# A change to a kernel

A Trainium2 kernel in raw Bass. Each change is traced through the code before it is run; then its result is given, and at the end why.

## The inputs

From the reference program:

~~~python
D_MODEL = 1024
BATCH = 1
SEQ = 1024
DEPTH = 2
HEAD_DIM = 64
BRANCH_WIDTH = D_MODEL
A_Q_HEADS = BRANCH_WIDTH // HEAD_DIM
A_KV_HEADS = 2
A_WINDOW = 128
B_Q_HEADS = BRANCH_WIDTH // HEAD_DIM
B_KV_HEADS = 4
B_PAIRS = ((128, 1), (512, 4), (2048, 16))
N_GROUPS = len(B_PAIRS)
BLOCK = 128
ROT_DIM = HEAD_DIM // 4
ROPE_THETA = 500000.0
EPS = 1e-6
N_MIXERS = 2
N_A = (DEPTH + 1) // 2
N_B = DEPTH // 2
A_COLS = (A_Q_HEADS + 2 * A_KV_HEADS) * HEAD_DIM + BRANCH_WIDTH
B_GROUP_COLS = (B_Q_HEADS + 2 * B_KV_HEADS) * HEAD_DIM
B_COLS = N_GROUPS * B_GROUP_COLS + BRANCH_WIDTH
SCALE = HEAD_DIM ** -0.5
GRID_W = 64
CTX_LEN = 256
N_HEADS = 8
KV_HEADS = 2
GROUP = N_HEADS // KV_HEADS
HEAD_DIM_2 = D_MODEL // N_HEADS
Q_DIM = N_HEADS * HEAD_DIM_2
KV_DIM = KV_HEADS * HEAD_DIM_2
AXIS_DIM = HEAD_DIM_2 // 2
AXIS_PAIRS = AXIS_DIM // 2
ROPE_THETA_2 = 10000.0
Q_BLOCK = 128
ATTN_SCALE = 1.0 / math.sqrt(HEAD_DIM_2)
POOL_WINDOWS = (2, 4, 8, 16)
D_FF = 2816
CONV_W = 3
def setup_inputs(seed=0):
    out = dict(first_inputs(seed))
    for name, value in second_inputs(seed + 1).items():
        if name != "x":
            out[name + "_2"] = value
    return out
def setup_inputs(seed=0):
    import zlib
    import numpy as np
    out = dict(_drawn_inputs(seed))
    spreads = {}
    factors = {'norm_a': 8.0,
     'q_gain_a': 8.0,
     'k_gain_a': 8.0,
     'sinks_a': 8.0,
     'norm_b': 8.0,
     'q_gain_b': 8.0,
     'k_gain_b': 8.0,
     'g_pre_mix_2': 30.28,
     'g_post_ffn_2': 23.6,
     'g_q_2': 64.0,
     'g_k_2': 64.0,
     'b_pool_2': 200.0,
     'pool_scale_2': 200.0,
     'conv_b_2': 200.0,
     'c_2': 2.736,
     'ctx_2': 8.0,
     'c_ctx_2': 8.0,
     'b_mod_2': 8.0,
     'g_post_mix_2': 50.023,
     'g_pre_ffn_2': 8.0,
     'w_qkv_2': 8.0,
     'w_o_2': 8.0,
     'w_pool_2': 8.0,
     'w_up_2': 2.721,
     'conv_w_2': 2.99,
     'w_down_2': 2.721}
    for name, (base, spread) in spreads.items():
        noise = np.random.default_rng([zlib.crc32(name.encode()), seed]).standard_normal(out[name].shape)
        drawn = base * np.exp(spread * noise) if base else spread * noise
        out[name] = __import__('jax').numpy.asarray(drawn.astype(out[name].dtype))
    for name, factor in factors.items():
        out[name] = (out[name] * factor).astype(out[name].dtype)
    return out
~~~

## The kernel

This version passes the check below. Parts that the changes do not touch are left out, as marked.

~~~python
from contextlib import ExitStack
import numpy as np
import concourse.bass as bass
from concourse import mybir
F32 = mybir.dt.float32
F32R = mybir.dt.float32r
ALU = mybir.AluOpType
ACT = mybir.ActivationFunctionType
AX_X = mybir.AxisListType.X
P = 128
D = 1024
KT = D // P
TILES = 8
EPS = 1e-6
HD = 64
# ... lines 16 to 20 left out
HALF = 8
# ... lines 22 to 29 left out
class Count:
    made = []
    def __init__(self, nc, ctx, name):
        self.sem, self.base = ctx.enter_context(nc.semaphore(name)), 0
        Count.made.append(self)
    def at(self, n):
        return self.base + n
    def passed(self, n):
        self.base += n
class Core:
    def __init__(self, nc, ctx):
        self.nc, self.ctx, self.n = nc, ctx, 0
# ... lines 42 to 44 left out
        self.raw2 = Count(nc, ctx, "raw2")
        self.raw3 = Count(nc, ctx, "raw3")
        self.split = Count(nc, ctx, "split")
        self.split_used = Count(nc, ctx, "split_used")
# ... lines 49 to 54 left out
        self.rstd = Count(nc, ctx, "rstd")
# ... lines 56 to 59 left out
        self.hi_done = Count(nc, ctx, "hi_done")
        self.lo_done = Count(nc, ctx, "lo_done")
# ... lines 62 to 64 left out
        self.links_pool = Count(nc, ctx, "links_pool")
# ... lines 66 to 79 left out
        self.values = Count(nc, ctx, "values")
# ... lines 81 to 98 left out
        self.expo = Count(nc, ctx, "expo")
# ... lines 100 to 164 left out
        self.beside0 = Count(nc, ctx, "beside0")
# ... lines 166 to 179 left out
        self.values_high = Count(nc, ctx, "values_high")
        self.values_low = Count(nc, ctx, "values_low")
        self.first_query = Count(nc, ctx, "first_query")
        self.one_over = Count(nc, ctx, "one_over")
        self.unit_raw = Count(nc, ctx, "unit_raw")
        self.unit_high = Count(nc, ctx, "unit_high")
        self.gate_stored = Count(nc, ctx, "gate_stored")
    def mark(self):
        return [c.base for c in Count.made]
    def enter(self, mark):
        for c, base in zip(Count.made, mark):
            c.base = base
    def sb(self, stack, name, shape, dt=F32):
        self.n += 1
# ... lines 194 to 196 left out
class Weights:
    RING = 4
    HALVES = 2
    def __init__(self, core, st, w, chunk0=0, at=None):
        self.core, self.w, self.chunk0, self.cw = core, w, chunk0, w.shape[3]
        if at is None:
            self.raw = core.sb(st, "w_raw", [P, self.HALVES, KT // self.HALVES, self.cw])
            self.hi = core.sb(st, "w_hi", [P, self.RING, self.cw], F32R)
            self.lo = core.sb(st, "w_lo", [P, self.RING, self.cw], F32R)
        else:
# ... lines 207 to 209 left out
            self.hi = place(f"w_hi_{core.n}", [P, self.RING, self.cw], F32R, offset=at + KT * row)
            self.lo = place(f"w_lo_{core.n}", [P, self.RING, self.cw], F32R, offset=at + (KT + self.RING) * row)
    def load(self, sp, c, h):
        KH = KT // self.HALVES
        sp.dma_start(self.raw[:, h], self.w[self.chunk0 + c, :, h * KH:(h + 1) * KH, :])\
          .then_inc((self.core.raw0, self.core.raw1)[h].sem, 16)
    def split(self, pool, c, k, raws=0, highs=0):
        core, KH = self.core, KT // self.HALVES
        h, s = k // KH, k % self.RING
        if k % KH == 0:
            landed = (core.raw0, core.raw1)[h]
            pool.wait_ge(landed.sem, landed.at(raws + 16 * (c + 1)))
            pool.nop(nofuse=True)
        pool.tensor_copy(self.hi[:, s], self.raw[:, h, k % KH]).then_inc(core.high.sem, 1)
        pool.wait_ge(core.high.sem, core.high.at(highs + c * KT + k + 1))
        pool.nop(nofuse=True)
        pool.tensor_tensor(self.lo[:, s], self.raw[:, h, k % KH], self.hi[:, s].bitcast(F32), ALU.subtract)\
# ... lines 227 to 230 left out
    def split_one(self, pool, k):
        core = self.core
        pool.wait_ge(core.raw0.sem, core.raw0.at(16))
        pool.nop(nofuse=True)
        raw, hi, lo = (x.rearrange("p o n -> p (o n)") for x in
                       (self.raw[:, 0, bass.ds(k, 1)], self.hi[:, bass.ds(k, 1)], self.lo[:, bass.ds(k, 1)]))
        pool.tensor_copy(hi, raw).then_inc(core.high.sem, 1)
        pool.wait_ge(core.high.sem, core.high.at(k + 1))
        pool.nop(nofuse=True)
        pool.tensor_tensor(lo, raw, hi.bitcast(F32), ALU.subtract).then_inc(core.split.sem, 1)
    def first_splits(self, pool, done=0):
        for k in range(done, self.RING):
            self.split(pool, 0, k)
def mixer_out(core, T, unsplit, old, weights, X, modulation, context):
    nc, (t_hi, t_lo), ps = core.nc, T, core.ps
    KH, CHUNKS, RING = KT // weights.HALVES, 2, weights.RING
    EARLY = 10
    modulation.SLOTS = 2
    with ExitStack() as st:
        modulation.buffers(st)
        assert nc.sbuf_base <= context.at
        with nc.Block() as block:
# ... lines 253 to 278 left out
            def _(pool):
                for n in range(RING, CHUNKS * KT):
# ... lines 281 to 283 left out
                    else:
                        pool.wait_ge(core.split_used.sem, core.split_used.at(before * (KT - 1) + at + 1))
# ... lines 286 to 292 left out
            def _(act):
                for k in range(KT):
                    act.activation(t_hi[:, k], unsplit[:, k], ACT.Copy).then_inc(core.hi_done.sem, 1)
# ... lines 296 to 303 left out
            def _(dve):
# ... lines 305 to 309 left out
                for k in range(KT):
                    dve.wait_ge(core.hi_done.sem, core.hi_done.at(k + 1))
                    dve.tensor_tensor(t_lo[:, k], unsplit[:, k], t_hi[:, k].bitcast(F32), ALU.subtract).then_inc(core.lo_done.sem, 1)
# ... lines 313 to 331 left out
            def _(pe):
                def high_products(m, k, s):
                    a = plain_tokens(t_hi, k, m)
                    nc.tensor.matmul(ps[:, m, :], a, weights.hi[:, s], start=(k == 0), stop=False)
                    nc.tensor.matmul(ps[:, m, :], a, weights.lo[:, s], start=False, stop=False)
                for c in range(CHUNKS):
                    for k in range(KT):
                        s = k % RING
                        pe.wait_ge(core.split.sem, core.split.at(c * KT + k + 1))
                        if c == 0 and k == 0:
                            pe.wait_ge(core.hi_done.sem, core.hi_done.at(1))
                            for m in range(TILES):
                                high_products(m, 0, 0)
                        if c == 0:
                            pe.wait_ge(core.lo_done.sem, core.lo_done.at(k + 1))
# ... lines 347 to 370 left out
def plain_tokens(t, k, m):
    return t[:, k, m * P:(m + 1) * P]
# ... lines 373 to 376 left out
    at = (i % 4) * 2 * P + i // 4
# ... lines 378 to 380 left out
        self.core, self.source = core, source
    def buffers(self, st, tiles):
        core = self.core
        self.tiles = tiles
        self.junk = core.sb(st, "squares", [P, 2, D])
        self.ss = core.sb(st, "sum_sq", [P, 2])
        self.rs = core.sb(st, "rstd", [P, 2])
# ... lines 388 to 392 left out
        core = self.core
# ... lines 394 to 398 left out
        core, ss, rs = self.core, self.ss[:, s:s + 1], self.rs[:, s:s + 1]
# ... lines 400 to 410 left out
        core = self.core
# ... lines 412 to 415 left out
    def passed(self):
        core = self.core
        core.sq.passed(self.tiles)
        core.rstd.passed(self.tiles + 2)
        core.links_pool.passed(self.tiles)
def turn(core, tiles, stage, T=None, scale=None, shift=None, plain=None, ahead=None, kept=None):
# ... lines 422 to 425 left out
        tmp = core.sb(st, "columns", [P, 2, KT, P])
# ... lines 427 to 524 left out
        self.tiles = tiles
# ... lines 526 to 533 left out
    def passed(self):
        pass
QUAD = 4
# ... lines 537 to 539 left out
class Group:
    def __init__(self, dilation, first, prev, gain, rotary, masks, drams, result=None, earlier=None, gate=None, sink=None, row_factors=None):
# ... lines 542 to 544 left out
        self.gain, self.rotary, self.masks, self.sink = gain, rotary, masks, sink
# ... lines 546 to 557 left out
    def columns(self, out, u, t):
# ... lines 559 to 564 left out
        self.core, self.w, self.raw = core, w, raw
        self.hi, self.lo = units[:, 0, 0], units[:, 0, 1]
# ... lines 567 to 569 left out
        core = self.core
# ... lines 571 to 574 left out
        core = self.core
# ... lines 576 to 578 left out
    def passed(self):
        self.core.unit_raw.passed(16)
        self.core.unit_high.passed(KT)
def mixer(core, T, w, groups, masks, columns, unit_tiles, ahead=None, by_fours=None):
    nc, (t_hi, t_lo) = core.nc, T
# ... lines 584 to 602 left out
    with ExitStack() as st:
# ... lines 604 to 606 left out
        sq = core.sb(st, "squares", [P, QK])
# ... lines 608 to 618 left out
        G = core.sb(st, "gate_rows", [P, 2, QUAD * HD])
# ... lines 620 to 655 left out
                    def at(stage, t=t, i=i):
                        lag = LAG[stage]
                        if isinstance(i, int) and not 0 <= i - lag < ITEMS:
                            return None
                        group = cur if t >= lag else before
                        if group is None:
                            return None
                        return At(i - lag, (t - lag) % TILES, group, u if t >= lag else u - 1)
# ... lines 664 to 690 left out
        with nc.Block() as block:
            @block.sync
            def _(sp):
                KH = KT // 2
# ... lines 695 to 744 left out
            def _(pool):
# ... lines 746 to 752 left out
                def step(pool, at, t, i, u, more):
# ... lines 754 to 798 left out
                    if a:
# ... lines 800 to 807 left out
                        rstd = rs[:, a.par, 0:a.heads]
# ... lines 809 to 825 left out
            def _(pe):
                def project_part(a, t, ks):
                    for k in ks:
# ... lines 829 to 836 left out
                        hi, lo = tokens(a, k, t)
# ... lines 838 to 930 left out
            def _(act):
# ... lines 932 to 935 left out
                def step(act, at, t, i, u, more):
# ... lines 937 to 947 left out
                    if a:
# ... lines 949 to 951 left out
                        for h in range(a.heads):
                            act.activation(scaled[:, h * HD:(h + 1) * HD], z[:, a.q, h * HD:(h + 1) * HD], ACT.Copy,
                                           scale=rs[:, a.par, h:h + 1]).then_inc(core.normed.sem, 1)
# ... lines 955 to 1167 left out
def latent_attention(core, q, columns, first, rotary, kT_hi, kT_lo, v, v_low, ahead, first_columns, columns_of_first_head):
# ... lines 1169 to 1178 left out
    with ExitStack() as st:
        qs, scaled, gain, qsum, qrs = first.rows, first.scaled, first.gain[:], first.sums, first.roots
        squares = core.sb(st, "query_squares", [P, D])
# ... lines 1182 to 1194 left out
        with nc.Block() as block:
# ... lines 1196 to 1220 left out
            def _(pe):
# ... lines 1222 to 1256 left out
                def out(pe, p, j, half):
# ... lines 1258 to 1264 left out
                    for kt in HALF_KEYS[half]:
                        hi, lo = (x[:, kt, kv * HD2:(kv + 1) * HD2] for x in (v_hi, v_low))
# ... lines 1267 to 1474 left out
        self.core = core
# ... lines 1476 to 1497 left out
class FeedForward:
# ... lines 1499 to 1503 left out
        self.core, self.combined, self.y, self.w_up, self.w_down = core, combined, y, w_up, w_down
# ... lines 1505 to 1510 left out
        self.hi = [place("up_high_even", [P, 7, 4, P], F32R, base + HI0_AT), place("up_high_odd", [P, 7, 4, P], F32R, base + HI1_AT)]
        self.lo = [place("up_low_even", [P, 7, 4, P], F32R, base + LO0_AT), place("up_low_odd", [P, 7, 4, P], F32R, x_at + 4 * RKB)]
# ... lines 1513 to 1521 left out
        last = place("hidden_last", [P, 2, 512], F32R, base + LAST_AT + 2 * RKB)
# ... lines 1523 to 1545 left out
        core, combined, cv, stored, final = self.core, self.combined, self.cv, self.stored, self.final
# ... lines 1547 to 1580 left out
        core = self.core
# ... lines 1582 to 1587 left out
        core = self.core
# ... lines 1589 to 1595 left out
        core = self.core
# ... lines 1597 to 1602 left out
        core = self.core
# ... lines 1604 to 1614 left out
        core = self.core
# ... lines 1616 to 1623 left out
        core = self.core
# ... lines 1625 to 1633 left out
        core = self.core
# ... lines 1635 to 1639 left out
        core, gate, val, cv, bank, final, high = self.core, self.gate, self.val, self.cv, self.bank, self.final, self.high
# ... lines 1641 to 1698 left out
        core = self.core
# ... lines 1700 to 1704 left out
        core = self.core
# ... lines 1706 to 1719 left out
        core, gate, val, cv, bank, final = self.core, self.gate, self.val, self.cv, self.bank, self.final
# ... lines 1721 to 1792 left out
    def first_half(self, pe, n):
        core = self.core
# ... lines 1795 to 1798 left out
        core, nc, final = self.core, self.core.nc, self.final
# ... lines 1800 to 1855 left out
    def passed(self):
        core = self.core
        for c, n in ((core.raw0, 16 * FT), (core.up_hi, 3 * FT), (core.up_lo, 3 * FT), (core.weight_sums, 4 * FT), (core.products, 7 * FT),
                     (core.parts_act, 3 * FT), (core.parts_dve, 5 * FT), (core.gate_mid, FT), (core.gate_used, 2 * FT), (core.expo, FT),
                     (core.hidden, FT), (core.stored0, 8 * FT), (core.stored1, 8 * FT), (core.raw2, 32 * FT), (core.raw3, 32 * FT),
                     (core.down_hi, 4 * FT), (core.down_lo, 4 * FT), (core.up_used, 2 * (FT - 1) - 1), (core.acc, 16),
                     (core.acc_used_act, 4 if self.tail.TAKES_SUMS else 8), (core.acc_used_dve, 4 if self.tail.TAKES_SUMS else 8)):
            c.passed(n)
class OutWeights:
    def __init__(self, core, base, w):
        self.core, self.w = core, w
        core.n += 1
        at = core.nc.alloc_sbuf_tensor_at
# ... lines 1869 to 1880 left out
    def split(self, pool, c, k):
        core, n = self.core, c * KT + k
        if k % 4 == 0:
            landed = (core.raw0, core.raw1)[k // 4]
# ... lines 1885 to 1893 left out
class OutProjection:
    SLOTS = TILES + 2
    SPLIT_EARLY = KT // 2
    def __init__(self, core, base, X, kept, factor_row, scale, shift, weights, ahead):
        self.core, self.X, self.kept, self.weights, self.combined = core, X, kept, weights, ahead.combined
        self.factor_row, self.scale, self.shift, self.ahead = factor_row, scale, shift, ahead
        at, K = core.nc.alloc_sbuf_tensor_at, RKB // 4
# ... lines 1901 to 1916 left out
    def landed(self, eng, m):
# ... lines 1918 to 1924 left out
        core = self.core
# ... lines 1926 to 1929 left out
        core, weights = self.core, self.weights
# ... lines 1931 to 1953 left out
        core, rs, weights = self.core, self.rs, self.weights
# ... lines 1955 to 1972 left out
    def scalar(self, act):
        core, X, T, ps = self.core, self.X, self.T, self.core.ps
        columns = X[:].rearrange("p m (k t) -> p k m t", t=P)
# ... lines 1976 to 1986 left out
        def first_half(m):
# ... lines 1988 to 2002 left out
        def normed_columns(m):
            act.wait_ge(core.n_turned.sem, core.n_turned.at(m + 1))
            for k in range(4):
                act.activation(self.own(m // 2)[2 * (m % 2)][:, k * P:(k + 1) * P], ps[:, self.turn_bank(m), k * P:(k + 1) * P], ACT.Identity,
                               scale=self.scale[:, k:k + 1], bias=self.shift[:, k:k + 1]).then_inc(core.n_columns.sem, 1)
# ... lines 2008 to 2058 left out
    def vector(self, dve):
        core, X, T, rs, ps = self.core, self.X, self.T, self.rs, self.core.ps
        columns = X[:].rearrange("p m (k t) -> p k m t", t=P)
# ... lines 2062 to 2135 left out
    def tensor(self, pe):
        core, nc, ps, T, weights = self.core, self.core.nc, self.core.ps, self.T, self.weights
# ... lines 2138 to 2164 left out
        for m in range(TILES):
# ... lines 2166 to 2171 left out
            for k in range(KT):
                if m == 0:
                    pe.wait_ge(core.split.sem, core.split.at(KT + k + 1))
                if m == 0 and k == 0:
                    pe.wait_ge(core.lo_done.sem, core.lo_done.at(KT))
# ... lines 2177 to 2183 left out
        def first_half(n):
# ... lines 2185 to 2198 left out
    def passed(self):
        core, n = self.core, TILES
        for c, each in ((core.raw0, 32), (core.raw1, 32), (core.split, 2 * KT), (core.high, 2 * KT), (core.split_used, KT - 1),
                        (core.acc, 2 * n), (core.acc_used_dve, n), (core.hi_done, KT), (core.lo_done, KT),
                        (core.x_squared, n), (core.x_mean, 1), (core.y_squared, n), (core.y_mean, n), (core.y_rstd, n), (core.y_scaled, n),
                        (core.x_new, n), (core.n_squared, n),
                        (core.n_mean, n), (core.n_rstd, n), (core.n_rows, n), (core.n_turned, n), (core.n_columns, 4 * n),
                        (core.n_columns_dve, 4 * n), (core.n_high, n), (core.n_low, n), (core.combined, 2 * n), (core.combined_high, 2 * PAIRS),
                        (core.combined_low, PAIRS), (core.combined_low_dve, PAIRS), (core.x_kept, 16 * n), (core.post_row, 16),
                        (core.ready0, 8 * n), (core.ready1, 8 * n)):
            c.passed(each)
class Final:
    TAKES_SUMS = True
    def __init__(self, core, base, X, kept, factor_row, out):
        self.core, self.X, self.kept, self.factor_row, self.out = core, X, kept, factor_row, out
        at = core.nc.alloc_sbuf_tensor_at
# ... lines 2215 to 2219 left out
        core = self.core
# ... lines 2221 to 2228 left out
        core = self.core
# ... lines 2230 to 2232 left out
        core = self.core
# ... lines 2234 to 2244 left out
    def scalar_tile(self, act, m):
        core = self.core
# ... lines 2247 to 2258 left out
        act.activation(self.rs[:, m:m + 1], self.ss[:, m:m + 1], ACT.Identity, scale=1.0 / D, bias=core.eps[:]).then_inc(core.y_mean.sem, 1)
# ... lines 2260 to 2266 left out
        core, rs = self.core, self.rs
# ... lines 2268 to 2277 left out
        core, y = self.core, self.X[:, m]
# ... lines 2279 to 2288 left out
    def vector(self, dve):
        core, X = self.core, self.X
        dve.wait_ge(core.ready1.sem, core.ready1.at(16 * (TILES - EARLY)))
        for m in range(EARLY, TILES):
# ... lines 2293 to 2296 left out
            for cols in (slice(0, D),) if m < TILES - 1 else (slice(0, 512), slice(512, D)):
# ... lines 2298 to 2301 left out
    def passed(self):
        core, n = self.core, TILES
        for c, each in ((core.y_squared, n), (core.y_mean, n), (core.y_rstd, n), (core.y_scaled, n), (core.x_new, n + 1), (core.post_row, 16),
                        (core.ready0, 8 * n), (core.ready1, 8 * n), (core.loads, 16 * n + 16)):
            c.passed(each)
def opening(core, I, T, X, vec, vcol, nsink, c_row, row_factors, modulation, gate_rows, unit, columns_at):
    nc, (t_hi, t_lo) = core.nc, T
    KH, CHUNKS = KT // 2, 2
    arrived = (core.raw2, core.raw3, core.early0, core.early1, core.early2, core.early3, core.gates0, core.gates1)
    with ExitStack() as st:
        core.sb(st, "w_first_units", [P, 3, KT, UCOLS])
        columns = nc.alloc_sbuf_tensor_at("x_columns", [P, KT, TILES * P], F32, offset=columns_at)
        G = core.sb(st, "gate", [P, TILES, 512])
        weights = Weights(core, st, I["w_gate_a"])
        RING = weights.RING
        modulation.SLOTS = 2
        modulation.unread = core.sb(st, "mod_products", [P, 2, D])
        modulation.raw = core.sb(st, "mod_weights", [P, modulation.SLOTS, 2, D])
        modulation.sums = core.sb(st, "mod_sums", [P, 2, modulation.blocks])
        ctx_row = core.sb(st, "silu_ctx", [P, D])
        modulation.rows = (c_row, ctx_row[:])
# ... lines 2323 to 2328 stand in the diff
                w = I["w_gate_a"]
                def column(k):
# ... lines 2331 to 2337 stand in the diff
                sp.dma_start(weights.raw[:, 1], w[0, :, KH:KT]).then_inc(core.raw1.sem, 16)
                for k in range(KH, KT):
                    column(k)
                for n in range(2):
                    sp.dma_start(modulation.rows[n], I["c_rows"][n].partition_broadcast(P)).then_inc(core.beside0.sem, 16)
                for q in range(modulation.SLOTS):
                    modulation.load(sp, q)
                sp.dma_start(X[:], I["x"][0].rearrange("(m p) n -> p m n", p=P)).then_inc(core.post_row.sem, 16)
                sp.dma_start(core.ident[:], I["identity"]).then_inc(core.pre_rows.sem, 16)
                sp.dma_start(nsink[:], I["sinks"].partition_broadcast(P)).then_inc(core.row_vectors.sem, 16)
                for h in range(2):
                    sp.wait_ge(core.split.sem, core.split.at((h + 1) * KH))
                    sp.dma_start(weights.raw[:, h], w[1, :, h * KH:(h + 1) * KH]).then_inc((core.raw0, core.raw1)[h].sem, 16)
                for q in range(modulation.SLOTS, 7):
                    modulation.load(sp, q)
                for c in range(CHUNKS):
                    for m in range(TILES):
# ... lines 2355 to 2361 stand in the diff
            @block.gpsimd
            def _(pool):
                def landed(n):
                    pool.wait_ge(n.sem, n.at(16))
                    pool.nop(nofuse=True)
                def split(n):
                    h, k, s = (n % KT) // KH, n % KT, n % RING
                    if n >= RING:
                        before, at = divmod(n - RING, KT)
                        if at == KT - 1:
                            pool.wait_ge(core.acc.sem, core.acc.at((before + 1) * TILES))
                        else:
                            pool.wait_ge(core.split_used.sem, core.split_used.at(before * (KT - 1) + at + 1))
                        pool.nop(nofuse=True)
                    pool.tensor_copy(weights.hi[:, s], weights.raw[:, h, k % KH]).then_inc(core.high.sem, 1)
                    pool.wait_ge(core.high.sem, core.high.at(n + 1))
                    pool.nop(nofuse=True)
                    pool.tensor_tensor(weights.lo[:, s], weights.raw[:, h, k % KH], weights.hi[:, s].bitcast(F32), ALU.subtract)\
                        .then_inc(core.split.sem, 1)
                for k in range(KT):
                    if k in (0, 1, KH):
                        landed({0: core.raw0, 1: core.ready2, KH: core.raw1}[k])
# ... lines 2384 to 2386 left out
                pool.tensor_scalar(row_factors[:], sums[:], 1.0 / D, EPS, ALU.mult, ALU.add).then_inc(core.links_pool.sem, 1)
                pool.wait_ge(core.links_pool.sem, core.links_pool.at(1))
                pool.nop(nofuse=True)
                pool.wait_ge(core.values.sem, core.values.at(1))
                pool.nop(nofuse=True)
                pool.tensor_tensor(row_factors[:], row_factors[:], core.minus_half[:, 0:TILES], ALU.pow).then_inc(core.rstd.sem, 1)
                for k in range(KT):
                    if k % KH == 0:
                        half = (core.raw0, core.raw1)[k // KH]
                        pool.wait_ge(half.sem, half.at(32))
                        pool.nop(nofuse=True)
# ... lines 2398 to 2407 stand in the diff
                act.wait_ge(core.post_row.sem, core.post_row.at(16))
                for m in range(TILES):
                    if m:
                        act.wait_ge(core.sq.sem, core.sq.at(m))
                    act.activation(squares, X[:, m], ACT.Square, accum_out=sums[:, m:m + 1]).then_inc(core.sq.sem, 1)
                act.wait_ge(core.rstd.sem, core.rstd.at(1))
                for c in range(CHUNKS):
# ... lines 2415 to 2417 left out
                    for m in range(TILES):
                        act.wait_ge(core.acc.sem, core.acc.at(c * TILES + m + 1))
                        act.activation(G[:, m], core.ps[:, m, :], ACT.Silu, scale=row_factors[:, m:m + 1]).then_inc(core.acc_used_act.sem, 1)
            @block.vector
            def _(dve):
                dve.memset(core.ones[:], 1.0)
# ... lines 2424 to 2434 stand in the diff
                dve.wait_ge(core.row_vectors.sem, core.row_vectors.at(16))
                dve.tensor_scalar(nsink[:], nsink[:], -1.0, None, ALU.mult)
# ... lines 2437 to 2448 stand in the diff
                            out, a, b = core.ps[:, m, :], plain_tokens(t_hi, k, m), plain_tokens(t_lo, k, m)
                            nc.tensor.matmul(out, a, weights.hi[:, s], start=(k == 0), stop=False)
                            nc.tensor.matmul(out, a, weights.lo[:, s], start=False, stop=False)
                            last = nc.tensor.matmul(out, b, weights.hi[:, s], start=False, stop=(k == KT - 1))
                            if k == KT - 1:
                                last.then_inc(core.acc.sem, 1)
                        if k < KT - 1:
                            last.then_inc(core.split_used.sem, 1)
                pe.wait_ge(core.pre_rows.sem, core.pre_rows.at(16))
# ... lines 2458 to 2468 stand in the diff
    def __init__(self, core, w, first, blocks, rows, outs, bias, both=0):
        self.core, self.w, self.first, self.blocks, self.both = core, w, first, blocks, both
        self.rows, self.outs, self.bias = rows, outs, bias
        self.pairs, self.landed = blocks // 2, (core.mod_landed0, core.mod_landed1, core.mod_landed2)
# ... lines 2473 to 2478 left out
    def load(self, sp, q):
        core = self.core
        if q >= self.SLOTS:
            sp.wait_ge(core.mod_sums.sem, core.mod_sums.at(self.before(2 * (q - self.SLOTS + 1))))
        at = self.first + 2 * q
        sp.dma_start(self.raw[:, q % self.SLOTS], self.w[at:at + 2].rearrange("b p n -> p b n")).then_inc(self.landed[q % self.SLOTS].sem, 16)
    def products(self, dve, a, b):
        core = self.core
        for n in range(a, b):
            q = n // 2
            if n % 2 == 0:
                landed = self.landed[q % self.SLOTS]
                dve.wait_ge(landed.sem, landed.at(16 * (q // self.SLOTS) + 16))
            for v in range(2 if n < self.both else 1):
# ... lines 2493 to 2495 left out
                dve.tensor_tensor_reduce(out=self.unread[:, i % 2], in0=self.raw[:, q % self.SLOTS, n % 2], in1=self.rows[v], scale=1.0, scalar=0.0,
                                         op0=ALU.mult, op1=ALU.add, accum_out=self.sums[:, v, n:n + 1]).then_inc(core.mod_sums.sem, 1)
    def shift(self, dve):
        core = self.core
        dve.wait_ge(core.mod_sums.sem, core.mod_sums.at(self.before(self.blocks)))
        for v, out in enumerate(self.outs):
            n = self.both if v else self.blocks
            cols = slice(self.first, self.first + n)
            dve.tensor_tensor(out[:, cols], self.sums[:, v, 0:n], self.bias[:, cols], ALU.add)
    def passed(self):
        for s, c in enumerate(self.landed[:self.SLOTS]):
            c.passed(16 * len(range(s, self.pairs, self.SLOTS)))
        self.core.mod_sums.passed(self.before(self.blocks))
def out_and_gate(core, T, unsplit, old, kept, weights, w_gate, norm_row, X, modulation, gate_rows, w_unit, units):
    nc, (t_hi, t_lo), ps = core.nc, T, core.ps
    KH, EARLY = KT // 2, 16
    with ExitStack() as st:
# ... lines 2513 to 2516 left out
        G = place("gate_b", [P, TILES, 512], F32, offset=second_at)
# ... lines 2518 to 2531 left out
        def parts(n):
# ... lines 2533 to 2535 left out
            if c < 2:
                return weights.hi[:, k % KH], weights.lo[:, k % KH]
# ... lines 2538 to 2543 left out
        with nc.Block() as block:
            @block.sync
            def _(sp):
# ... lines 2547 to 2561 left out
                sp.wait_ge(core.lo_done.sem, core.lo_done.at(KT))
# ... lines 2563 to 2584 left out
                for c in range(2):
                    for m in range(TILES):
                        sp.wait_ge(core.acc_used_act.sem, core.acc_used_act.at(c * TILES + m + 1))
                        sp.dma_start(gate_rows(m, c), G[:, m]).then_inc(core.gate_stored.sem, 16)
                sp.wait_ge(core.x_kept.sem, core.x_kept.at(16 * TILES))
            @block.gpsimd
            def _(pool):
                def split(n):
                    k = n % KT
                    if n == KT + KH:
                        pool.wait_ge(core.split_used.sem, core.split_used.at(KH + 1))
                    elif KH <= n < KT or KT + KH < n < 2 * KT:
                        pool.wait_ge(core.split_used.sem, core.split_used.at(n - KH + 1 if n < KT else n - KT + 1))
                    elif n >= 2 * KT + KH:
                        pool.wait_ge(core.split_used.sem, core.split_used.at(n - KT - KH + 1))
                    if k % KH == 0:
                        raw_landed(pool, n)
                    hi, lo = parts(n)
                    raw = weights.raw[:, k // KH, k % KH]
                    pool.nop(nofuse=True)
                    pool.tensor_copy(hi, raw).then_inc(core.high.sem, 1)
                    pool.wait_ge(core.high.sem, core.high.at(n + 1))
                    pool.nop(nofuse=True)
                    pool.tensor_tensor(lo, raw, hi.bitcast(F32), ALU.subtract).then_inc(core.split.sem, 1)
                for n in range(KH, 2 * KT):
                    split(n)
                for m in range(TILES):
                    pool.wait_ge(core.y_mean.sem, core.y_mean.at(m + 1))
                    pool.nop(nofuse=True)
                    pool.tensor_tensor(rs[:, m:m + 1], rs[:, m:m + 1], core.minus_half[:, 0:1], ALU.pow).then_inc(core.rstd.sem, 1)
# ... lines 2615 to 2619 left out
            def _(act):
                for k in range(KT):
                    act.activation(t_hi[:, k], unsplit[:, k], ACT.Copy).then_inc(core.hi_done.sem, 1)
                def high(m):
                    act.wait_ge(core.turned.sem, core.turned.at(m + 1))
                    act.activation(tile(t_hi, m), turned(m), ACT.Copy).then_inc(core.hi_done.sem, 1)
                for m in range(TILES):
# ... lines 2627 to 2633 left out
                    act.activation(rs[:, m:m + 1], ss[:, m:m + 1], ACT.Identity, scale=1.0 / D, bias=core.eps[:]).then_inc(core.y_mean.sem, 1)
# ... lines 2635 to 2676 left out
            def _(pe):
                def high_products(out, n, m, first):
                    (hi, lo), a = parts(n), plain_tokens(t_hi, n % KT, m)
                    nc.tensor.matmul(out, a, hi, start=first, stop=False)
                    nc.tensor.matmul(out, a, lo, start=False, stop=False)
# ... lines 2682 to 2757 left out
class Context:
    def __init__(self, core, rows, w, gain, scales, shifts, pre):
        place, at = core.nc.alloc_sbuf_tensor_at, CONTEXT_AT
        self.core, self.rows_dram, self.w, self.gain, self.scales, self.shifts, self.pre = core, rows, w, gain, scales, shifts, pre
# ... lines 2762 to 2767 left out
        self.at = at - 12 * D
# ... lines 2769 to 2772 left out
        core = self.core
# ... lines 2774 to 2776 left out
    def weights_high(self, act, k):
        landed = (self.core.ready0, self.core.ready1)[k % 2]
# ... lines 2779 to 2781 left out
        core = self.core
# ... lines 2783 to 2785 left out
    def squares(self, dve, t, unread):
        core = self.core
# ... lines 2788 to 2792 left out
        core = self.core
# ... lines 2794 to 2800 left out
        core = self.core
# ... lines 2802 to 2807 left out
        core = self.core
# ... lines 2809 to 2811 left out
        core = self.core
# ... lines 2813 to 2818 left out
    def columns_act(self, act, t):
        core = self.core
        act.wait_ge(core.n_turned.sem, core.n_turned.at(t + 1))
        act.wait_ge(core.x_new.sem, core.x_new.at(4))
        for k in range(KT):
            column, turned = self.turned(t, k)
            act.activation(column, turned, ACT.Identity, scale=self.pre[:, 0, k:k + 1], bias=self.shifts[0][:, k:k + 1]).then_inc(core.n_columns.sem, 1)
    def columns_dve(self, dve, t):
        core = self.core
        dve.wait_ge(core.n_turned.sem, core.n_turned.at(t + 1))
        for k in range(KT):
            column, turned = self.turned(t, k)
            dve.tensor_scalar(column, turned, self.pre[:, 0, k:k + 1], self.shifts[0][:, k:k + 1], ALU.mult, ALU.add).then_inc(core.n_columns_dve.sem, 1)
    def high(self, act, t):
        core, made = self.core, (self.core.n_columns, self.core.n_columns_dve)[t]
# ... lines 2834 to 2836 left out
        core = self.core
# ... lines 2838 to 2840 left out
    def passed(self):
        core, n = self.core, CTX_TILES
        for c, each in ((core.loads, 16), (core.ready0, 8 * KT), (core.ready1, 8 * KT), (core.up_hi, KT), (core.up_lo, KT), (core.y_squared, n),
                        (core.y_mean, 1), (core.y_rstd, 1), (core.x_new, 4), (core.n_rows, n), (core.n_turned, n), (core.n_columns, KT),
                        (core.n_columns_dve, KT), (core.n_high, n)):
            c.passed(each)
class FirstQueries:
    def __init__(self, core, st, front, X, tables, gain):
        self.core, self.X, self.tables, self.gain_dram = core, X, tables, gain
# ... lines 2850 to 2854 left out
        self.gain = core.nc.alloc_sbuf_tensor_at("gain_queries", [P, D], F32, offset=C_ROW_AT)
# ... lines 2856 to 2861 left out
        core = self.core
# ... lines 2863 to 2870 left out
        core, done = self.core, self.core.first_query
# ... lines 2872 to 2878 left out
        core, done = self.core, self.core.first_query
# ... lines 2880 to 2895 left out
    def passed(self):
        self.core.first_query.passed(12)
    def made_before(self):
        core = self.core
# ... lines 2900 to 2902 left out
class Latents:
# ... lines 2904 to 2906 left out
        self.core, self.X, self.kept, self.w, self.gain_k_dram = core, X, kept, w, gain_k
# ... lines 2908 to 2910 left out
        at = core.nc.alloc_sbuf_tensor_at
# ... lines 2912 to 2915 left out
        self.landed = (core.raw0, core.raw1, core.raw2, core.raw3)
# ... lines 2917 to 2919 left out
        self.junk = core.sb(st, "squares", [P, D])
# ... lines 2921 to 2932 left out
    def halves(self, t):
        return (*half_turned(self.k_rows[:, t % 2], KV2), *turn_tables(self.tables, t - CTX_TILES, KV2))
    def sync(self, sp):
        core = self.core
# ... lines 2937 to 2953 left out
    def gpsimd(self, pool):
        core, t4 = self.core, self.t
        def rstd(t):
# ... lines 2957 to 2990 left out
    def scalar(self, act):
        core, ps = self.core, self.core.ps
# ... lines 2993 to 2999 left out
        def columns(t):
# ... lines 3001 to 3052 left out
    def vector(self, dve):
        core, ps, t4 = self.core, self.core.ps, self.t
# ... lines 3055 to 3060 left out
        def columns(t):
# ... lines 3062 to 3129 left out
        core, nc, ps = self.core, self.core.nc, self.core.ps
# ... lines 3131 to 3188 left out
    def passed(self):
        core, n = self.core, ALL_TILES
        self.first.passed()
        for c, each in ((core.y_squared, TILES), (core.y_mean, TILES), (core.y_rstd, TILES), (core.n_rows, TILES), (core.n_turned, TILES),
                        (core.n_columns, 4 * TILES), (core.n_columns_dve, 4 * TILES), (core.hi_done, TILES), (core.lo_done, TILES), (core.raw0, 32),
                        (core.raw1, 32), (core.raw2, 32), (core.raw3, 32), (core.high, 2 * KT), (core.up_lo, KT), (core.split, KT), (core.products, n), (core.gate, TILES), (core.val, TILES),
                        (core.parts_act, 2 * n), (core.acc_used_dve, TILES), (core.acc_used_act, TILES), (core.sq, n), (core.sums, n),
                        (core.links_pool, n), (core.rstd, n), (core.normed, n), (core.staged, n), (core.rot_dve, 3 * TILES),
                        (core.rot_pool, 3 * TILES), (core.kq_turned, n), (core.kq_hi, n), (core.kq_out_dve, n), (core.links_act, 1),
                        (core.turned, 1), (core.shifted, 11), (core.constants, 48), (core.x_kept, 16), (core.ready1, 16)):
            c.passed(each)
# ... lines 3200 to 3219 left out
class PoolMix:
# ... lines 3221 to 3225 left out
        def at(name, shape, dt, offset):
            return core.nc.alloc_sbuf_tensor_at(f"{name}_{core.n}", shape, dt, offset=base + int(offset * RKB))
# ... lines 3228 to 3272 left out
    def sync_early(self, sp, f):
        core, I = self.core, self.I
# ... lines 3275 to 3296 left out
    def beside_landed(self, p):
        landed = (self.core.beside0, self.core.beside1)[p % 2]
# ... lines 3299 to 3301 left out
    def load_beside(self, sp, p):
# ... lines 3303 to 3309 left out
        landed = (core.beside0, core.beside1)[p % 2]
# ... lines 3311 to 3431 left out
    def scalar(self, act):
# ... lines 3433 to 3462 left out
        def normed_columns(m):
            act.wait_ge(core.n_turned.sem, core.n_turned.at(m + 1))
            for k in range(4):
                act.activation(self.own(m // 2)[2 * (m % 2)][:, k * P:(k + 1) * P], ps[:, 6, k * P:(k + 1) * P], ACT.Identity,
                               scale=self.scale[:, k:k + 1], bias=self.shift[:, k:k + 1]).then_inc(core.n_columns.sem, 1)
# ... lines 3468 to 3532 left out
    def vector_early(self, dve, f):
        core = self.core
        if f == 0:
            halves = self.bias[:].rearrange("p (k n) -> p k n", n=P)
# ... lines 3537 to 3699 left out
    def tensor(self, pe):
# ... lines 3701 to 3723 left out
        def mix(m):
# ... lines 3725 to 3731 left out
            for half in range(2):
                bank = ps[:, 4 + half]
                nc.tensor.matmul(bank, self.one[:], self.bias[:, half * 512:half * 512 + 512], start=True, stop=False)
                for g in (2 * half, 2 * half + 1):
                    for k in range(2):
                        out, hi, lo = bank[:, (g % 2) * 256:(g % 2) * 256 + 256], self.d_hi[:, m % 2, 2 * g + k], self.d_lo[:, m % 2, 2 * g + k]
# ... lines 3738 to 3775 left out
    def passed(self):
        core, n = self.core, TILES
        for c, each in ((core.y_squared, n), (core.sq, n - EARLY), (core.gate_mid, n - EARLY), (core.y_mean, n), (core.y_rstd, n), (core.y_scaled, 2 * n - EARLY), (core.x_new, n),
                        (core.x_squared, n), (core.x_mean, n), (core.x_rstd, n), (core.h_scaled, n), (core.h_rows, n),
                        (core.pooled, 2 * PAIRS), (core.mixed, n), (core.mixed_squared, n),
                        (core.mixed_mean, n), (core.mixed_rstd, n), (core.mixed_scaled, n), (core.x_next, n), (core.n_squared, n),
                        (core.n_mean, n), (core.n_rstd, n), (core.n_rows, n), (core.n_turned, n), (core.n_columns, 4 * n), (core.n_columns_dve, 4 * n),
                        (core.n_high, n), (core.n_low, n), (core.combined, 2 * n), (core.combined_high, 2 * PAIRS), (core.combined_low, PAIRS),
                        (core.combined_low_dve, PAIRS), (core.h_high, n), (core.h_low, n), (core.means_high, 1), (core.means_low, 2), (core.d_high, n), (core.d_low, n), (core.bias_high, 2), (core.bias_rows, 2), (core.pool_ready, 4),
                        (core.post_row, 16), (core.pre_rows, 32), (core.constants, 16 * 5), (core.x_kept, 16 * n), (core.ready0, 8 * n), (core.ready1, 8 * n), (core.beside0, 288), (core.beside1, 288)):
            c.passed(each)
# ... lines 3787 to 4049 left out
~~~

## The check

Each version is built for the chip and then run in the instruction-level simulator with its race detector on. The run must end, and the outputs must be finite and agree with the reference within bounds. A version can fail by a data race, a semaphore race, a deadlock, NaN or inf, wrong values, a read of memory that it has not written, or a refusal by the build. The simulator fills memory that was never written with NaN and refuses most reads of bytes that still belong to an earlier tile. The race detector takes semaphore waits and drains, with what follows from them, as order. Queue order serves between TensorE's matmuls and transposes, except in the row-tile case below; on another engine it does not order a compute instruction's write after an earlier compute instruction's read, whatever the distance. It also counts as data races, when nothing orders them, two engines on one PSUM bank and 32-partition quadrant, reads included; two matmuls from different row tiles of one tiling mode into one bank and quadrant; and two Pool instructions in which different Q7 cores both read or both write the same 16 partitions, the cores being counted from each operand's start partition. A wait on an engine's compute instruction covers its earlier compute instructions. Most reads of SBUF or PSUM bytes last written under another tensor's name are refused, padding included.

## Change 1, to the kernel above

~~~diff
--- before.py
+++ after.py
@@ -2323,6 +2323,8 @@
         squares = G[:, 0:2].rearrange("p a n -> p (a n)")
         sums = core.sb(st, "row_sums", [P, TILES])
         gain = vcol("norm_a")
+        halves = (slice(0, TILES * P // 2), slice(TILES * P // 2, TILES * P))
+        parts_of = [(0, halves[0]), (0, halves[1])] + [(k, slice(0, TILES * P)) for k in range(1, KT)]
         with nc.Block() as block:
             @block.sync
             def _(sp):
@@ -2331,7 +2333,8 @@
                     sp.dma_start(columns[:, k], I["x_columns"][:, k]).then_inc(arrived[k].sem, 16)
                 sp.dma_start(weights.raw[:, 0, 0:1], w[0, :, 0:1]).then_inc(core.raw0.sem, 16)
                 sp.dma_start(vec[:], I["vectors"]).then_inc(core.constants.sem, 16)
-                column(0)
+                for h in range(2):
+                    sp.dma_start(columns[:, 0, halves[h]], I["x_columns"][:, 0, halves[h]]).then_inc(arrived[0].sem, 16)
                 sp.dma_start(weights.raw[:, 0, 1:KH], w[0, :, 1:KH]).then_inc(core.ready2.sem, 16)
                 for k in range(1, KH):
                     column(k)
@@ -2355,7 +2358,7 @@
                         sp.wait_ge(core.acc_used_act.sem, core.acc_used_act.at(c * TILES + m + 1))
                         sp.dma_start(gate_rows(m, c), G[:, m]).then_inc(core.gate_stored.sem, 16)
                     if c == 0:
-                        sp.wait_ge(core.lo_done.sem, core.lo_done.at(KT))
+                        sp.wait_ge(core.lo_done.sem, core.lo_done.at(KT + 1))
                         unit.load(sp)
                         for q in range(7, modulation.pairs):
                             modulation.load(sp, q)
@@ -2398,10 +2401,12 @@
                     split(KT + k)
             @block.scalar
             def _(act):
+                act.wait_ge(core.values.sem, core.values.at(1))
+                act.activation(squares[:, 0:1], core.ones[:, 0:1], ACT.Silu)
                 act.wait_ge(core.constants.sem, core.constants.at(16))
-                for k in range(KT):
-                    act.wait_ge(arrived[k].sem, arrived[k].at(16))
-                    act.activation(t_hi[:, k], columns[:, k], ACT.Copy, scale=gain[:, k:k + 1]).then_inc(core.hi_done.sem, 1)
+                for n, (k, cols) in enumerate(parts_of):
+                    act.wait_ge(arrived[k].sem, arrived[k].at(32 if n == 1 else 16))
+                    act.activation(t_hi[:, k, cols], columns[:, k, cols], ACT.Copy, scale=gain[:, k:k + 1]).then_inc(core.hi_done.sem, 1)
                 act.wait_ge(core.beside0.sem, core.beside0.at(32))
                 for n in range(2):
                     act.activation(modulation.rows[n], modulation.rows[n], ACT.Silu).then_inc(core.expo.sem, 1)
@@ -2424,11 +2429,11 @@
                 dve.memset(core.eps[:], EPS)
                 dve.memset(core.minus_half[:], -0.5).then_inc(core.values.sem, 1)
                 dve.wait_ge(core.constants.sem, core.constants.at(16))
-                for k in range(KT):
-                    dve.wait_ge(core.hi_done.sem, core.hi_done.at(k + 1))
-                    dve.scalar_tensor_tensor(t_lo[:, k], columns[:, k], gain[:, k:k + 1], t_hi[:, k].bitcast(F32), ALU.mult, ALU.subtract)\
-                       .then_inc(core.lo_done.sem, 1)
-                dve.wait_ge(core.lo_done.sem, core.lo_done.at(KT))
+                for n, (k, cols) in enumerate(parts_of):
+                    dve.wait_ge(core.hi_done.sem, core.hi_done.at(n + 1))
+                    dve.scalar_tensor_tensor(t_lo[:, k, cols], columns[:, k, cols], gain[:, k:k + 1], t_hi[:, k, cols].bitcast(F32), ALU.mult,
+                                             ALU.subtract).then_inc(core.lo_done.sem, 1)
+                dve.wait_ge(core.lo_done.sem, core.lo_done.at(KT + 1))
                 dve.wait_ge(core.expo.sem, core.expo.at(2))
                 modulation.products(dve, 0, modulation.blocks)
                 modulation.shift(dve)
@@ -2437,12 +2442,29 @@
                 unit.low(dve)
             @block.tensor
             def _(pe):
+                def high_products(k, m):
+                    out, a, s = core.ps[:, m, :], plain_tokens(t_hi, k, m), k % RING
+                    core.nc.tensor.matmul(out, a, weights.hi[:, s], start=(k == 0), stop=False)
+                    core.nc.tensor.matmul(out, a, weights.lo[:, s], start=False, stop=False)
+                def first_products():
+                    for h in range(2):
+                        tiles = range(h * TILES // 2, (h + 1) * TILES // 2)
+                        pe.wait_ge(core.hi_done.sem, core.hi_done.at(h + 1))
+                        for m in tiles:
+                            high_products(0, m)
+                        pe.wait_ge(core.lo_done.sem, core.lo_done.at(h + 1))
+                        for m in tiles:
+                            last = core.nc.tensor.matmul(core.ps[:, m, :], plain_tokens(t_lo, 0, m), weights.hi[:, 0], start=False, stop=False)
+                    last.then_inc(core.split_used.sem, 1)
                 for c in range(CHUNKS):
                     for k in range(KT):
                         s = k % RING
                         pe.wait_ge(core.split.sem, core.split.at(c * KT + k + 1))
+                        if c == 0 and k == 0:
+                            first_products()
+                            continue
                         if c == 0:
-                            pe.wait_ge(core.lo_done.sem, core.lo_done.at(k + 1))
+                            pe.wait_ge(core.lo_done.sem, core.lo_done.at(k + 2))
                         for m in range(TILES):
                             if c and k == 0:
                                 pe.wait_ge(core.acc_used_act.sem, core.acc_used_act.at(m + 1))
@@ -2458,11 +2480,11 @@
     modulation.passed()
     unit.passed()
     for c in arrived:
-        c.passed(16)
+        c.passed(32 if c is arrived[0] else 16)
     for c, n in ((core.raw0, 32), (core.raw1, 32), (core.ready2, 16), (core.constants, 16), (core.post_row, 16), (core.pre_rows, 16),
                  (core.row_vectors, 16), (core.gate_stored, 16 * TILES * CHUNKS), (core.high, KT * CHUNKS), (core.split, KT * CHUNKS),
                  (core.split_used, (KT - 1) * CHUNKS), (core.acc, TILES * CHUNKS), (core.acc_used_act, TILES * CHUNKS), (core.sq, TILES),
-                 (core.links_pool, 1), (core.values, 1), (core.rstd, 1), (core.hi_done, KT), (core.lo_done, KT), (core.expo, 2), (core.beside0, 32)):
+                 (core.links_pool, 1), (core.values, 1), (core.rstd, 1), (core.hi_done, KT + 1), (core.lo_done, KT + 1), (core.expo, 2), (core.beside0, 32)):
         c.passed(n)
 class Modulation:
     SLOTS = 3
~~~

### Trace

1. The diff, hunk by hunk.
   - Setup: adds `halves` (columns 0:512 and 512:1024) and `parts_of`, nine entries: (0, first half), (0, second half), then k = 1..7 whole.
   - Sync: `column(0)` becomes two DMAs into `columns[:, 0, halves[h]]`, each adding 16 to `arrived[0]`, which is `core.raw2`.
   - Sync: the wait before `unit.load(sp)` moves from `KT` to `KT + 1` on `lo_done`.
   - Scalar: a wait on `values`, a one-column Silu from `core.ones` into `squares[:, 0:1]` (bytes of `G`), then nine Copy activations with waits on `arrived`.
   - Vector: nine subtracts, waiting `hi_done` 1..9 and raising `lo_done` to 9.
   - Tensor: `first_products` replaces the k = 0 trip of c = 0; later trips wait `lo_done` at k + 2.
   - Totals: `arrived[0]` passes 32, `hi_done` and `lo_done` pass KT + 1.

2. Counts of `hi_done` and `lo_done`. KT = 8, so `parts_of` has 2 + 7 = 9 entries. ACT increments `hi_done` once per entry, reaching 9; DVE waits n + 1, so entry 0 waits 1, entry 4 (k = 3) waits 5, entry 8 (k = 7) waits 9. `lo_done` also reaches 9. PE at c = 0, k = 1 waits 3, which is entry 2, k = 1; at k = 7 it waits 9, entry 8. Both agree with the new totals, and sync's wait at KT + 1 = 9 covers the last subtract. These counts are right.

3. PE slot and bank bookkeeping. At c = 0, k = 0, `split` at 1 has been awaited, so slot 0 of hi and lo is ready. `first_products` with h = 0 covers m = 0..3 (token columns 0:512, exactly `halves[0]`), with h = 1 covering m = 4..7 (512:1024). Each bank gets its start matmul with `start=(k == 0)`, then hi·lo, then lo·hi with `start=False`. Each m has its own bank `ps[:, m, :]`, so one bank's start flag does not clear another's bits, as the Trainium skill's PSUM page confines that clear to the output's bank. `last` after h = 1 is m = 7; its increment of `split_used` is one, matching the old trip's one. Matmuls complete in program order, by the TensorE page, so this releases slot 0 properly. `split_used` still totals 7 per chunk, `acc` is still raised at k = 7. No fault.

4. Names and operands. `core.nc.tensor.matmul` is the same object as `nc`. `t_hi[:, k, cols]` and `columns[:, k, cols]` are SBUF slices of one shape; gain is `[P, 1]`. `core.ones` is written by `dve.memset(core.ones[:], 1.0)` ahead of the `minus_half` memset that raises `values`, and a wait on an engine's compute instruction covers its earlier compute instructions, so `values.at(1)` orders the read of `ones[:, 0:1]`. Nothing is read unwritten here.

5. The dummy Silu's output. It writes `squares[:, 0:1]` with no increment. The next writer is the `ACT.Square` at m = 0 into `squares`, after waits on `constants`, `arrived`, `beside0` and `post_row`. Those are DMA counts that do not follow from the Silu. Does anything order the two writes besides the ACT queue? The printed Square loop waits `core.sq.at(m)` from m = 1 on, which orders Square m after Square m - 1, but at m = 0 it has no wait. The Trainium skill calls ScalarE strict FIFO in its queue; whether the detector accepts two writes by one engine on that is not stated for a write after a write. This stays an open doubt, many instructions later than the next item.

6. The shared semaphore of the split column. The sync queue issues
   `sp.dma_start(columns[:, 0, halves[h]], ...).then_inc(arrived[0].sem, 16)` for h = 0 and h = 1 back to back. Nothing waits between them. ACT waits `arrived[0].at(32 if n == 1 else 16)`: entry 0 waits base + 16, entry 1 waits base + 32. Can base + 16 be reached other than by the first DMA's whole increment?

7. Each of these DMAs has 128 partitions as its outer dimension, so it runs on 16 engines, each posting +1 when its own share has landed. The DMA page of the Trainium skill says two in-flight DMAs on one semaphore let the earlier threshold pass before the earlier DMA has fully landed, since the later one's early engines fill the count; completion is not FIFO per issuing engine. With, say, 12 shares of h = 0 and 4 shares of h = 1 landed, the semaphore stands at 16. ACT then reads `columns[:, 0, 0:512]` while some partitions of it are not yet written.

8. Might another line order the two DMAs? Before them sync issues only `weights.raw[:, 0, 0:1]` and `vec` with no wait between; ACT's `constants` wait covers the `vec` load, not the two half-column loads issued after it. The ordinary trips use eight separate semaphores in `arrived`, one per column, so the former wait at 16 could be met by a single increment only. `raw0` reaches 32 too, but its second load comes after `sp.wait_ge(core.split.sem, ...)`, which follows from Pool having waited for the first 16; that is ordered. In the new pair nothing does this. The wait at 16 can be met by either DMA's increments: a semaphore race.

9. The other wait, at 32, needs both transfers and is sound. `passed` of 32 for `arrived[0]` matches the two increments, so no later stage sees a shifted base. The second half's transfer writes bytes apart from the first, so the two writes do not collide. Whoever used `raw2` later starts at base + 32.

10. Weighing. The race at `arrived[0].at(16)` is met in ACT's first data instruction, and the unordered pair is present on every schedule as a structure, whether or not a given run reads stale data. The same wait also leaves a read of `columns` unordered with the first DMA's write, which might be described as a data race, but its cause and first report concern the semaphore. The dummy Silu against the first Square is a weaker and later doubt. Deadlock is unlikely since all counts balance, and arithmetic is unchanged. The forecast is a semaphore race.

Verdict before the run: it fails with a semaphore race (chance of passing: 7 in 100).

### Result

The version failed with a semaphore race.

~~~text
SemaphoreRace: Activation (I-242) waits for semaphore $102 raw2 >= 16, which can be met by SP (I-60) (incremented it to 16) and also by SP (I-61) (incremented it to 32): on hardware the wait may pass after either.
~~~

## Trying a fix

Steps 6 to 8 found this: ACT's entry 0 wait is I-242, on `raw2` (`arrived[0]`) at 16, and SP's I-60 and I-61 are the two half-column loads. Each half needs its own count; `ready0` has no printed use in `opening`. Step 5's unordered Silu is mended too.

~~~diff
--- before.py
+++ after.py
@@ -2335,5 +2335,5 @@
                 sp.dma_start(vec[:], I["vectors"]).then_inc(core.constants.sem, 16)
                 for h in range(2):
-                    sp.dma_start(columns[:, 0, halves[h]], I["x_columns"][:, 0, halves[h]]).then_inc(arrived[0].sem, 16)
+                    sp.dma_start(columns[:, 0, halves[h]], I["x_columns"][:, 0, halves[h]]).then_inc((arrived[0], core.ready0)[h].sem, 16)
                 sp.dma_start(weights.raw[:, 0, 1:KH], w[0, :, 1:KH]).then_inc(core.ready2.sem, 16)
                 for k in range(1, KH):
@@ -2406,5 +2406,6 @@
                 act.wait_ge(core.constants.sem, core.constants.at(16))
                 for n, (k, cols) in enumerate(parts_of):
-                    act.wait_ge(arrived[k].sem, arrived[k].at(32 if n == 1 else 16))
+                    landed = core.ready0 if n == 1 else arrived[k]
+                    act.wait_ge(landed.sem, landed.at(16))
                     act.activation(t_hi[:, k, cols], columns[:, k, cols], ACT.Copy, scale=gain[:, k:k + 1]).then_inc(core.hi_done.sem, 1)
                 act.wait_ge(core.beside0.sem, core.beside0.at(32))
@@ -2415,4 +2416,6 @@
                     if m:
                         act.wait_ge(core.sq.sem, core.sq.at(m))
+                    else:
+                        act.wait_ge(core.hi_done.sem, core.hi_done.at(KT + 1))
                     act.activation(squares, X[:, m], ACT.Square, accum_out=sums[:, m:m + 1]).then_inc(core.sq.sem, 1)
                 act.wait_ge(core.rstd.sem, core.rstd.at(1))
@@ -2481,6 +2484,6 @@
     unit.passed()
     for c in arrived:
-        c.passed(32 if c is arrived[0] else 16)
-    for c, n in ((core.raw0, 32), (core.raw1, 32), (core.ready2, 16), (core.constants, 16), (core.post_row, 16), (core.pre_rows, 16),
+        c.passed(16)
+    for c, n in ((core.raw0, 32), (core.raw1, 32), (core.ready0, 16), (core.ready2, 16), (core.constants, 16), (core.post_row, 16), (core.pre_rows, 16),
                  (core.row_vectors, 16), (core.gate_stored, 16 * TILES * CHUNKS), (core.high, KT * CHUNKS), (core.split, KT * CHUNKS),
                  (core.split_used, (KT - 1) * CHUNKS), (core.acc, TILES * CHUNKS), (core.acc_used_act, TILES * CHUNKS), (core.sq, TILES),
~~~

Each half now raises its own semaphore once by 16, so each wait has one source. `passed` moves `ready0` by the same 16, which keeps later bases right; the risk is a use of `ready0` in a left-out line of this stage. Waiting for `hi_done` at 9 before the first Square covers the earlier Silu, so the possible write-after-write race is closed. ACT itself issued those nine increments earlier, so no deadlock arises. A pass is likely. Chance of passing: 89 in 100.

The patched version passed the check.

The run confirms that one semaphore per half removes the race, and that `ready0` with its 16 in `passed` upsets no later count; the patched version was not run on a chip. The patch cures the fault and keeps both halves of the load in flight. The `hi_done` wait before the first Square was not tested alone, and a count of 1 would already cover the Silu. "Step 5's unordered Silu": step 5 leaves that as "an open doubt".

## Why change 1 failed

The rule comes from the message, and the DMA page that step 7 names gives the reason: each participating engine posts its own +1, so an intermediate count on a semaphore that two DMAs in flight share does not show which has landed. That page reports stale partitions seen on trn2 in such a case, so the fault is real on a chip: ACT could convert old bytes of `columns`. Before the change, `column(0)` was one DMA with one increment of 16.

The trace in hindsight. The forecast was right. Steps 6 to 8 decided it, and step 7's 12 + 4 = 16 holds. Step 10 is wrong in "met in ACT's first data instruction": the first ACT activation is the dummy Silu on `core.ones`, and the racing wait stands before the second. The other counts hold: nine entries, 9 on `hi_done` and `lo_done`, seven `split_used` per chunk. Step 5's doubt about the Silu and the first Square is not settled: the failing run did not report that pair, and the patched version orders it with a wait on `hi_done`, so no passing run had it unordered.

To carry over. When one DMA is split into two so that a consumer can start on the first part, check that each part in flight has its own semaphore, or that the second part's increments are ordered after the wait on the first part or after the increments that this wait counts: otherwise an intermediate count on a shared one does not show which part has landed.
